# A change to a kernel

A Trainium2 kernel in raw Bass. Each change is traced through the code before it is run; then its result is given, and at the end why.

## The inputs

From the reference program:

~~~python
D_MODEL = 2048
BATCH = 1
SEQ = 256
DEPTH = 1
RET_HEADS = 4
RET_HEAD_DIM = 256
RET_WIDTH = RET_HEADS * RET_HEAD_DIM
RET_CHUNK = 128
RET_ROPE_THETA = 10000.0
MOBA_HEADS = 8
MOBA_HEAD_DIM = 128
MOBA_WIDTH = MOBA_HEADS * MOBA_HEAD_DIM
MOBA_BLOCK = 256
MOBA_TOPK = 3
MOBA_Q_CHUNK = 64
ROPE_THETA = 500000.0
ROT_DIM = MOBA_HEAD_DIM // 4
D_FF = 5632
CONV_WIDTH = 3
EPS = 1e-6
IN_SIZES = (RET_WIDTH, RET_WIDTH, RET_WIDTH, RET_WIDTH,
            MOBA_WIDTH, MOBA_WIDTH, MOBA_WIDTH,
            D_MODEL, D_MODEL)
IN_TOTAL = sum(IN_SIZES)
BRANCH_WIDTH = 1024
N_BRANCH = 3
A_HEADS = 8
A_KV_HEADS = 2
A_HEAD_DIM = 128
A_WIDTH = A_HEADS * A_HEAD_DIM
IDX_HEADS = 16
IDX_DIM = 64
TOPK_MAX = 256
IDX_SCALE = (IDX_DIM ** -0.5) * (IDX_HEADS ** -0.5)
A_SCALE = A_HEAD_DIM ** -0.5
B_HEADS = 8
B_Q_RANK = 512
B_KV_RANK = 256
B_NOPE = 128
B_ROPE = 64
B_QK_DIM = B_NOPE + B_ROPE
B_V = 128
B_WIDTH = B_HEADS * B_V
B_SCALE = B_QK_DIM ** -0.5
ROPE_THETA_2 = 10000.0
def setup_inputs(seed=0):
    out = dict(first_inputs(seed))
    for name, value in second_inputs(seed + 1).items():
        if name != "x":
            out[name + "_2"] = value
    return out
def setup_inputs(seed=0):
    import zlib
    import numpy as np
    out = dict(_drawn_inputs(seed))
    spreads = {}
    factors = {'ret_norm_w': 3.061,
     'conv_b': 6.304,
     'norm_g_2': 5.932,
     'mem_norm_g_2': 8.0,
     'a_q_norm_g_2': 8.0,
     'a_k_norm_g_2': 8.0,
     'b_q_lat_norm_g_2': 8.0,
     'b_kv_lat_norm_g_2': 8.0,
     'b_q_norm_g_2': 8.0,
     'b_k_norm_g_2': 8.0,
     'c_q_norm_g_2': 8.0,
     'c_k_norm_g_2': 8.0}
    for name, (base, spread) in spreads.items():
        noise = np.random.default_rng([zlib.crc32(name.encode()), seed]).standard_normal(out[name].shape)
        drawn = base * np.exp(spread * noise) if base else spread * noise
        out[name] = __import__('jax').numpy.asarray(drawn.astype(out[name].dtype))
    for name, factor in factors.items():
        out[name] = (out[name] * factor).astype(out[name].dtype)
    return out
~~~

## The kernel

This version passes the check below. Parts that the changes do not touch are left out, as marked.

~~~python
from contextlib import ExitStack
import concourse.bass as bass
import numpy as np
from concourse import mybir
F32 = mybir.dt.float32
F32R = mybir.dt.float32r
I32 = mybir.dt.int32
ALU = mybir.AluOpType
ACT = mybir.ActivationFunctionType
AX_X = mybir.AxisListType.X
ds = bass.ds
P = 128
D = 2048
# ... lines 14 to 16 left out
CH = 512
GK = 2
KT = D // P
RING = 4
# ... lines 21 to 25 left out
NCH = D // CH
GD = KT // GK
GW = W // P // GK
FB = FF // CH
FT = CH // P
NFT = 2 * FF // P
CAUS = 3 * P
LASTA = 400
BUCKETS, REL_HEADS = 32, 8
NBIAS = NCH * 3
POSN = 64 + S
PHASES = [
    ("moba_proj", 6 * GD, 6), ("ret_proj", 8 * GD, 8), ("merge_moba", NCH * (GD + GW), 2 * NCH),
    ("gates_ret", NCH * GD, NCH), ("up_ret", NCH * GW, NCH), ("out1", NCH * GD, NCH), ("mem0", GD, 1),
    ("ffn", (FB * 3 - 1) * GD, 0), ("mem1", GD, 1), ("ffn_down", GD, 0), ("mem2", 2 * GD, 2),
    ("c_proj", 4 * GD, 4), ("a_proj", 8 * GD, 8), ("b_proj", 3 * GD, 3),
    ("gates_b0", GD, 1), ("merge_c", NCH * (GD + GW), 2 * NCH), ("b_up", 3 * 2 + 4, 7), ("gates_b1", GD, 1),
    ("merge_a", NCH * (GD + GW), 2 * NCH), ("gates_b", 2 * GD, 2), ("up_b", NCH * GW, NCH), ("out2", NCH * GD, NCH)]
GROUP0, PROD0 = {}, {}
_g = _n = 0
for _name, _groups, _prods in PHASES:
    GROUP0[_name], PROD0[_name] = _g, _n
    _g, _n = _g + _groups, _n + _prods
GROUPS = _g
MOBA0, RET0, C0, A0, B0, HEADS = 0, 8, 12, 16, 24, 32
PAR = {}
def _columns(table, *widths):
    at = 0
    for name, n in widths:
        table[name] = (at, n)
        at += n
    return at
# ... lines 58 to 64 stand in the diff
    c = np.zeros((P, NCON + 4 * CAUS), np.float32)
    def put(name, value):
        o, n = CON[name]
        c[:, o:o + n] = np.asarray(value, np.float32).reshape(-1, n)
    i = np.arange(P)
    tri = i[None, :] <= i[:, None]
    put("ident", np.eye(P))
    put("mask", np.concatenate([np.where(tri, 0, NEG), np.zeros((P, P)), np.where(tri, 0, NEG)], 1))
    decay = np.zeros((P, 4, CAUS))
    for h in range(4):
        lg = np.log1p(-np.exp2(-5.0 - h))
        own = np.where(tri, np.exp(lg * np.maximum(i[:, None] - i[None, :], 0)), 0)
        across = np.exp(lg * (i[:, None] + 1.0)) * np.exp(lg * (P - 1.0 - i[None, :]))
        decay[:, h] = np.concatenate([own.T, across.T, own.T], 1) / 16.0
    c[:, NCON:] = decay.reshape(P, -1)
    pos = np.arange(S, dtype=np.float32)
    def angles(theta, dim):
        inv = np.float32(theta) ** (-np.arange(0, dim, 2, dtype=np.float32) / np.float32(dim))
        return (pos[:, None] * inv[None, :].astype(np.float32)).astype(np.float32).astype(np.float64)
    a = angles(10000.0, 256).reshape(T, P, P).transpose(1, 0, 2)
    put("rcos", np.cos(a).reshape(P, -1))
    put("rsin", np.sin(a).reshape(P, -1))
    a = angles(500000.0, 32).reshape(T, P, 16).transpose(1, 0, 2).reshape(P, 1, -1).repeat(2, 1)
    put("mcos", np.cos(a).reshape(P, -1))
    put("msin", np.sin(a).reshape(P, -1))
    inv = (1.0 / (np.float32(10000.0) ** (np.arange(0, 64, 2, dtype=np.float32) / np.float32(64)))).astype(np.float32)
    put("freq", inv)
    n = np.arange(1, 4096)
    large = 16 + (np.log(n.astype(np.float32) / np.float32(16)) / np.float32(np.log(8.0)) * np.float32(16)).astype(np.int32)
    bucket = np.where(n < 16, n, np.minimum(large, 31))
    low = np.array([-3.0e9] + [n[bucket >= b][0] for b in range(1, 32)], np.float32)
    high = np.append(low[1:], np.float32(3.0e9))
# ... lines 97 to 99 left out
    put("half", np.full(32, -0.5))
    put("hpi", np.pi / 2)
    return c
class At:
    def __init__(self, base, i=0, per=0):
        self.base, self.i, self.per = base, i, per
    def count(self, k=0):
        return self.base + k + self.i * self.per if self.per else self.base + k
    def slot(self, k):
        return (self.base + k) % RING
    def turn(self, k):
        n = (self.base + k) // RING
        return n + self.i * (self.per // RING) if self.per else n
class Chain:
    def __init__(self, wait, sem):
        self.wait, self.sem, self.total, self.k, self.i, self.per = wait, sem, 0, 0, 0, 0
# ... lines 116 to 124 left out
def build(nc, x_in, mem_in, w_stream, params, final_w, pos_pack, constants, out):
    with ExitStack() as ctx:
        def sem(name):
            return ctx.enter_context(nc.semaphore(name))
# ... lines 129 to 136 left out
        KB = 1024
        at_x, at_ht, at_pa, at_pb, at_u2 = take(16 * KB), take(32 * KB), take(36 * KB), take(16 * KB), take(16 * KB)
        at_u0, at_u1 = take(16 * KB), take(16 * KB)
        X = sb("X", [P, T, D], F32, at_x)
        HT = sb("HT", [P, KT, 2, S], F32R, at_ht)
# ... lines 142 to 146 left out
        MEMT = sb("MEMT", [P, KT, 2, S], F32R, at_pb)
# ... lines 148 to 165 left out
        BIAS = sb("BIAS", [P, REL_HEADS, CAUS], F32, at_u2)
# ... lines 167 to 185 left out
        RAW = sb("RAW", [P, RING, GK, CH], F32, take(16 * KB))
        WH = sb("WH", [P, RING, GK, CH], F32R, take(16 * KB))
        WL = sb("WL", [P, RING, GK, CH], F32R, take(16 * KB))
        CONST = sb("CONST", [P, NCON], F32, take(4 * NCON // 32 * 32 + 32))
        PARAM = sb("PARAM", [P, NPAR], F32, take(4 * NPAR // 32 * 32 + 32))
# ... lines 191 to 201 left out
        M8 = sb("M8", [P, T, 8], F32, take(64))
        assert cursor[0] <= nc.sbuf_usable_end
        PS = ctx.enter_context(nc.psum_tensor("PS", [P, 8, 512], F32))
        bias_scratch = nc.dram_tensor("bias_scratch", (64, 3, 32, P), F32, kind="Internal").ap()
        x_scratch = nc.dram_tensor("x_scratch", (S, D), F32, kind="Internal").ap()
        def con(name, rows=P):
            o, n = CON[name]
            return CONST[0:rows, o:o + n]
        def par(name, k=0, n=1):
            o = k + PAR[name][0]
            return PARAM[:, ds(o, n)]
        def gate_chunk(col):
            return SGX[:, ds(col * T, T * CH)].rearrange("p (t n) -> p t n", t=T)
        ident = con("ident")
        IK, IW, KV_LAT, KPE = slice(0, 64), 64, slice(80, 336), slice(336, 400)
        PB_KV, PB_Z, PB_KPE = slice(512, 768), 768, slice(768 + W, 768 + W + 64)
        def rows(dram):
            return dram.rearrange("(t p) d -> p t d", p=P)
        raw_landed = [sem(f"raw_landed{s}") for s in range(RING)]
        hi_split = sem("hi_split")
        lo_split = sem("lo_split")
        group_used = sem("group_used")
        prod_free = sem("prod_free")
        ffn_free = sem("ffn_free")
        ffn_copied = sem("ffn_copied")
        ffn_sum = sem("ffn_sum")
        ffn_conv = sem("ffn_conv")
        ffn_silu = sem("ffn_silu")
        ffn_prod = sem("ffn_prod")
        ffn_hi = sem("ffn_hi")
        ffn_lo = sem("ffn_lo")
# ... lines 233 to 238 stand in the diff
        attn_loaded = sem("attn_loaded")
        par_loaded = sem("par_loaded")
        pos_loaded = sem("pos_loaded")
        norm_ms = sem("norm_ms")
        norm_rstd = sem("norm_rstd")
        norm_rows = sem("norm_rows")
        x_sq = sem("x_sq")
        tr_done = sem("tr_done")
        tr_hi = sem("tr_hi")
        tr_lo = sem("tr_lo")
        qk_raw = sem("qk_raw")
        qk_ms = sem("qk_ms")
        qk_fixed = sem("qk_fixed")
        qk_tr = sem("qk_tr")
        qkt_ready = sem("qkt_ready")
        scores = sem("scores")
        maxima = sem("maxima")
        probs = sem("probs")
        pt_done = sem("pt_done")
        pt_ready = sem("pt_ready")
        pv_done = sem("pv_done")
        o_ms = sem("o_ms")
        o_rstd = sem("o_rstd")
        o_rows = sem("o_rows")
        ot_done = sem("ot_done")
        ot_hi = sem("ot_hi")
        head_out = sem("head_out")
        gate_ready = sem("gate_ready")
        merged_ready = sem("merged_ready")
        rel_hi = sem("rel_hi")
        rel_lo = sem("rel_lo")
# ... lines 270 to 278 left out
        mem_loaded = sem("mem_loaded")
        fw_loaded = sem("fw_loaded")
        x_done = sem("x_done")
        x_stored = sem("x_stored")
        x_back = sem("x_back")
        idx_fixed = sem("idx_fixed")
        idx_tr = sem("idx_tr")
        idx_ready = sem("idx_ready")
        idx_dots = sem("idx_dots")
        idx_relu = sem("idx_relu")
        idx_sum = sem("idx_sum")
        sel_ready = sem("sel_ready")
        a_ms = sem("a_ms")
        bq_sq = sem("bq_sq")
        bk_sq = sem("bk_sq")
        bq_ms = sem("bq_ms")
        bk_ms = sem("bk_ms")
        lat_ms = sem("lat_ms")
        lat_rstd = sem("lat_rstd")
        lat_rows = sem("lat_rows")
        half_done = sem("half_done")
        out_ready = sem("out_ready")
        out_stored = sem("out_stored")
        dve_chain = sem("dve_chain")
        pool_chain = sem("pool_chain")
        act_chain = sem("act_chain")
        pool_held = sem("pool_held")
        block = ctx.enter_context(nc.Block())
        MOBA = dict(d=[128], causal=True, dv=128, scale=128 ** -0.5, u=1)
        RET = dict(d=[128, 128], causal=True, dv=256, scale=None, u=0)
        CMEM = dict(d=[128, 128], causal=False, dv=256, scale=256 ** -0.5, u=0)
        ASP = dict(d=[128], causal=True, dv=128, scale=128 ** -0.5, u=1)
# ... lines 311 to 317 stand in the diff
        TOPK_AT = 2 * PAIRS + 2
        def h3_tiles(p):
            return range(3 * p - 26 if p > 9 else 0, min(3 * p - 23, KT)) if p >= 9 else ()
        def merged_tiles(p):
            c, r = p // GW - 1, p % GW
            return [4 * c + 2 * (r - 1), 4 * c + 2 * (r - 1) + 1] if r in (1, 2) and c >= 0 else []
        @block.sync
        def _(sp):
# ... lines 326 to 335 stand in the diff
                    load(None, ds(r * RING + s, 1), s)
            for g in range(GROUPS // RING * RING, GROUPS):
                sp.wait_ge(lo_split, g + 1 - RING)
                load(g, ds(g, 1), g % RING)
        @block.gpsimd
        def _(pool):
            def hold(sem, value):
                pool.wait_ge(sem, value)
                pool.sem_inc(pool_held, 1)
            ch = Chain(hold, pool_chain)
            link = ch.link
            def rstd(n, ready, done_sem, value, ms=MS):
                hold(ready, value)
                link(pool.tensor_tensor(ms[:, 0:n], ms[:, 0:n], con("eps")[:, 0:n], ALU.add))
                ins = pool.tensor_tensor(ms[:, 0:n], ms[:, 0:n], con("half")[:, 0:n], ALU.pow)
                if done_sem is None:
                    link(ins)
                else:
                    ins.then_inc(done_sem, 1)
            def rotate(x1, x2, cos, sin, t1, t2, last_sem):
                link(pool.tensor_tensor(t1, x2, sin, ALU.mult))
                link(pool.tensor_tensor(t2, x1, sin, ALU.mult))
                link(pool.tensor_tensor(x1, x1, cos, ALU.mult))
# ... lines 359 to 365 stand in the diff
            with pool.Fori(0, 8) as h:
                ch.enter(h, 7)
                H = At(MOBA0, h, 1)
                hold(qk_tr, H.count(1))
                link(pool.tensor_copy(QK[:, 0, :, 0:P], MQKV[:, :, ds(h * P, P)]))
                link(pool.tensor_copy(QK[:, 1, :, 0:P], MQKV[:, :, ds(h * P + W, P)]))
                v = JK[:, 0:128].rearrange("p (z a t d) -> p z a t d", z=2, a=2, t=T)
                tab = [con(n).rearrange("p (a t d) -> p a t d", a=2, t=T) for n in ("mcos", "msin")]
                rotate(QK[:, :, :, 0:16], QK[:, :, :, 16:32], tab[0], tab[1], v[:, 0], v[:, 1], qk_fixed)
            ch.leave(8)
            hold(prod_free, 2 + 6 + 4)
            cos = con("rcos").rearrange("p (t d) -> p t d", t=T)
            sin = con("rsin").rearrange("p (t d) -> p t d", t=T)
            tmp = JK[:, 0:256].rearrange("p (t d) -> p t d", t=T)
            with pool.Fori(0, 4) as h:
                ch.enter(h, 2 * 5 + 1 + 1)
                H = At(RET0, h, 1)
                hold(qk_tr, H.count(1))
                for a in range(2):
                    x1 = PA[:, :, ds(h * 256 + a * W, P)]
                    x2 = PA[:, :, ds(h * 256 + (a * W + P), P)]
                    y1, y2 = QK[:, a, :, 0:P], QK[:, a, :, P:256]
                    link(pool.tensor_tensor(y1, x1, cos, ALU.mult))
                    link(pool.tensor_tensor(tmp, x2, sin, ALU.mult))
                    link(pool.tensor_tensor(y1, y1, tmp, ALU.subtract))
                    link(pool.tensor_tensor(y2, x2, cos, ALU.mult))
                    link(pool.tensor_tensor(tmp, x1, sin, ALU.mult))
                    ins = pool.tensor_tensor(y2, y2, tmp, ALU.add)
                    if a:
                        ins.then_inc(qk_fixed, 1)
                    else:
                        link(ins)
                hold(o_ms, At(0, h, 1).count(1))
                link(pool.tensor_tensor(MS[:, 0:2], MS[:, 0:2], con("eps")[:, 0:2], ALU.add))
                pool.tensor_tensor(MS[:, 0:2], MS[:, 0:2], con("half")[:, 0:2], ALU.pow).then_inc(o_rstd, 1)
            ch.leave(4)
            hold(head_out, RET0 + 4 + 1)
            hold(pos_loaded, 32)
            with pool.Fori(0, NCH) as i:
                for seg in range(3):
                    hold(dist_used, At(seg + 1, i, 3).count())
# ... lines 407 to 413 left out
            hold(x_stored, 16 * NCH)
            hold(prod_free, 2 + PROD0["a_proj"])
            with pool.Fori(0, 4) as h:
                ch.enter(h, 3)
                hold(qk_tr, At(C0, h, 1).count(1))
# ... lines 419 to 424 left out
            hold(prod_free, 2 + PROD0["b_proj"])
            hold(head_out, C0 + 4 + 1)
            link(pool.tensor_copy(QK[:, 1, :, 0:64], PAC[:, 7, :, IK]))
            pool.tensor_copy(QK[:, 1, :, 64:P], PAC[:, 7, :, IK]).then_inc(idx_fixed, 1)
            with pool.Fori(0, 2) as i:
                for p in range(4):
                    hold(idx_tr, At(1 + p, i, 4).count())
                    src = PAC[:, ds(i + 5, 1), :, p * P:(p + 1) * P].rearrange("p a t d -> p (a t) d")
                    pool.tensor_copy(QK[:, 0, :, 0:P], src).then_inc(idx_fixed, 1)
            def inverse_roots(ms):
                eps, half = [con(n)[:, 0:ms.shape[1] * ms.shape[2]].rearrange("p (t h) -> p t h", t=ms.shape[1])
                             for n in ("eps", "half")]
                link(pool.tensor_tensor(ms, ms, eps, ALU.add))
                link(pool.tensor_tensor(ms, ms, half, ALU.pow))
            hold(lat_ms, 1)
            link(pool.tensor_tensor(MS[:, 0:4], MS[:, 0:4], con("eps")[:, 0:4], ALU.add))
            pool.tensor_tensor(MS[:, 0:4], MS[:, 0:4], con("half")[:, 0:4], ALU.pow).then_inc(lat_rstd, 1)
            hold(a_ms, 1)
            inverse_roots(MST[:, 0])
            inverse_roots(MST[:, 1, :, 0:2])
            with pool.Fori(0, 2) as kv:
                for r in range(4):
                    hold(qk_tr, At(A0 + r, kv, 4).count(1))
# ... lines 448 to 453 left out
            hold(bq_ms, 1)
            hold(rope_ready, 1)
            inverse_roots(MST[:, 0])
            hold(bk_ms, 1)
            link(pool.tensor_tensor(MST[:, 1], MST[:, 1], MS[:, 4:6].unsqueeze(2).broadcast_to([P, T, 8]), ALU.add))
            inverse_roots(MST[:, 1])
            with pool.Fori(0, 8) as h:
                ch.enter(h, 1 + 1 + 5)
                hold(qk_tr, At(B0, h, 1).count(1))
# ... lines 463 to 473 left out
        def _(pe):
# ... lines 475 to 477 left out
            def rows_product(g, n, j, q, nq, left, cols=CH):
                pair = 2 * (n % 2)
                def body(slot):
                    for kk in range(GK):
                        k = q * GK + kk
                        for t in range(T):
                            hi, lo = left[:, k, 0, t * P:(t + 1) * P], left[:, k, 1, t * P:(t + 1) * P]
                            o = PS[:, pair + t, 0:cols]
                            pe.matmul(o, hi, WH[:, slot, kk, 0:cols], start=k == 0, stop=False)
                            pe.matmul(o, hi, WL[:, slot, kk, 0:cols], start=False, stop=False)
                            ins = pe.matmul(o, lo, WH[:, slot, kk, 0:cols], start=False, stop=k == nq * GK - 1)
                    return ins
                group(g, j, body)
            def product(g, n, j, nq, left, steps=None, before=None, cols=CH):
                pe.wait_ge(prod_free, n.count(1))
                for q in range(nq):
                    if before:
                        before(j + q)
                    rows_product(g, n.base, j + q, q, nq, left, cols)
# ... lines 497 to 511 left out
            def transposes(name, src, ks):
                for k in ks:
                    at = TR[name] + k
                    if at >= 4:
                        pe.wait_ge(tr_lo, at - 3)
                    for t in range(T):
                        ins = pe.transpose(PS[:, 4 + at % 4, t * P:(t + 1) * P], src[:, t, k * P:(k + 1) * P], ident)
                    ins.then_inc(tr_done, 1)
            def as_it_arrives(name, src):
                def before(q):
                    for k in pairs_ahead(q):
                        if k % FT == 0:
                            pe.wait_ge(x_first[k // FT], 16)
                    transposes(name, src, pairs_ahead(q))
# ... lines 526 to 536 left out
            def head_scores(br, H):
                pe.wait_ge(qkt_ready, H.count(1))
                last = len(br["d"]) - 1
                if br is RET:
                    for s, cols in enumerate((slice(0, S), slice(S, CAUS))):
                        for c in range(2):
                            ins = pe.matmul(PS[:, 6, cols], QKT[:, 1, c, s * P:(s + 1) * P], QKT[:, 0, c, s * P:S],
# ... lines 544 to 550 left out
                    for c, n in enumerate(br["d"]):
                        ins = pe.matmul(PS[:, 6, col:col + keys], QKT[0:n, 0, c, t * P:(t + 1) * P],
                                        QKT[0:n, 1, c, 0:keys], start=c == 0, stop=c == last)
                    col += keys
                ins.then_inc(scores, 1)
            def head_probs(br, H):
                pe.wait_ge(probs, H.count(1))
                for b in range(3 if br["causal"] else 4):
                    ins = pe.transpose(PS[:, 7, b * P:(b + 1) * P], PR[:, b * P:(b + 1) * P], ident)
                ins.then_inc(pt_done, 1)
            def head_values(br, H, v):
                pe.wait_ge(pt_ready, H.count(1))
                dv = br["dv"]
                blocks = ([[0], [1, 2]] if br["causal"] else [[0, 1], [2, 3]])
                for t in range(T):
                    for s, b in enumerate(blocks[t]):
                        ins = pe.matmul(PS[:, 4, t * dv:(t + 1) * dv], PT[:, b * P:(b + 1) * P], v(s),
                                        start=s == 0, stop=s == len(blocks[t]) - 1)
                ins.then_inc(pv_done, 1)
            def head_output(br, H):
                pe.wait_ge(o_rows, H.count(1))
                for c in range(br["dv"] // P):
                    for t in range(T):
                        ins = pe.transpose(PS[:, 5, c * S + t * P:c * S + (t + 1) * P], OF[:, t, c * P:(c + 1) * P], ident)
                ins.then_inc(ot_done, 1)
            def head_steps(br, H, v, at=(0, 1, 3, 4, 6), parts=2):
                return dict(zip(at, (lambda: head_transpose(br, H, parts), lambda: head_scores(br, H), lambda: head_probs(br, H),
                                     lambda: head_values(br, H, v), lambda: head_output(br, H))))
            pe.sem_inc(qk_tr, 1)
            pe.sem_inc(idx_tr, 1)
            pe.sem_inc(bias_done, 2)
            def warm_up(n):
# ... lines 583 to 597 stand in the diff
                pe.wait_ge(lo_split, 1)
                for kk, t, o in tiles:
                    ins = pe.matmul(o, HT[:, kk, 0, t * P:(t + 1) * P], WL[:, 0, kk, :], start=False, stop=False)
                ins.then_inc(group_used, 1)
            pe.wait_ge(warm_ready, 1)
            warm_up(9)
            pe.wait_ge(con_loaded, 16)
            first_group()
            arriving = as_it_arrives("h1", X)
            for q in range(1, GD):
                arriving(q)
                rows_product(At(0), 0, q, q, GD, HT)
            product(At(0), At(1), GD, GD, HT)
            product_loop("moba_proj", 3, [(GD, HT)] * 2, first=1)
            def moba_step(i, p):
                for r in range(2):
                    h = i * 2 + r
                    st = head_steps(MOBA, At(MOBA0 + r, i, 2), lambda s: MQKV[:, s, ds(h * P + 2 * W, P)], (2, 3, 5, 6, 7))
                    if p - 8 * r in st:
                        st[p - 8 * r]()
            product_loop("ret_proj", 4, [(GD, HT)] * 2, moba_step)
            def ret_step(i, p):
                st = head_steps(RET, At(RET0, i, 1), lambda s: PA[:, s, ds(i * 256 + 2 * W, 256)], (4, 5, None, 7, 10))
                if p in st:
                    st[p]()
            product_loop("merge_moba", NCH, [(GD, HT), (GW, U[1])], ret_step)
            def bias_step(i, p):
                if p not in BIAS_AT:
                    return
                k = At(BIAS_AT.index(p), i, len(BIAS_AT))
                pe.wait_ge(onehot, k.count(1))
# ... lines 629 to 644 left out
            def out_steps(name, chunks_before):
# ... lines 646 to 649 left out
                def before(p):
                    if p in (0, 6):
                        pe.wait_ge(tr_lo, TR[name] + (12 if p == 0 else KT))
# ... lines 653 to 659 left out
            def out1_steps(p):
                steps(p)
                if 4 <= p < 4 + KT:
# ... lines 663 to 665 left out
            pe.wait_ge(tr_lo, TR["mem"] + KT)
            straight("mem0", 1, GD, MEMT, mem0_steps)
            def ffn_up(g, u, j, before=None, products_before=None):
                half = 4 * (u.base % 2)
                pe.wait_ge(ffn_free, u.count(1))
                for q in range(GD):
                    if before:
                        before(q)
                    def body(slot):
                        late = q == 0 and products_before is not None
                        for fs in ((2, 3), (0, 1)) if late else (range(FT),):
                            if late and 0 in fs:
                                pe.wait_ge(prod_free, 2 + products_before)
                            for kk in range(GK):
                                k = q * GK + kk
                                for f in fs:
                                    pe.matmul(PS[:, half + f, :], WH[:, slot, kk, f * P:(f + 1) * P], HT[:, k, :, :],
                                              start=k == 0, stop=False, skip_group_check=True)
                                for f in fs:
                                    ins = pe.matmul(PS[:, half + f, 0:S], WL[:, slot, kk, f * P:(f + 1) * P], HT[:, k, 0, :],
                                                    start=False, stop=k == KT - 1, skip_group_check=True)
                        return ins
                    group(g, j + q, body)
            def ffn_down(g, u, j, blk, products_before=None):
                for c in range(NCH):
# ... lines 691 to 697 left out
                    for q in range(2):
                        def body(slot):
                            for kk in range(GK):
                                k = q * GK + kk
                                for t in range(T):
                                    hi, lo = ACTT[:, k, 0, t * P:(t + 1) * P], ACTT[:, k, 1, t * P:(t + 1) * P]
                                    o = PS[:, 4 * (v.base % 2) + 2 * (c % 2) + t, :]
                                    pe.matmul(o, hi, WH[:, slot, kk, :], start=k == 0, stop=False)
                                    pe.matmul(o, hi, WL[:, slot, kk, :], start=False, stop=False)
                                    ins = pe.matmul(o, lo, WH[:, slot, kk, :], start=False, stop=k == FT - 1)
# ... lines 708 to 731 left out
            pe.wait_ge(tr_lo, TR["h3"] + KT)
# ... lines 733 to 738 left out
            for m, cols in ((0, CH), (1, LASTA)):
                product(At(GROUP0["a_proj"] + 6 * GD), At(PROD0["a_proj"] + 6 + m), m * GD, GD, HT,
                        lambda p: c_step(3, p), None, cols)
            def index_step(_, p):
# ... lines 743 to 750 left out
                elif p % 2 == 0 and 0 < p // 2 <= PAIRS:
# ... lines 752 to 754 left out
                    for j in range(2):
                        q = slice(64 * j, 64 * j + 64)
# ... lines 757 to 795 left out
            def last_body(slot):
                for t in range(T):
                    for kk in range(GK):
                        k = (GD - 1) * GK + kk
                        hi, lo = HT[:, k, 0, t * P:(t + 1) * P], HT[:, k, 1, t * P:(t + 1) * P]
                        o = PS[:, 2 * (n.base % 2) + t, :]
                        pe.matmul(o, hi, WH[:, slot, kk, :], start=False, stop=False)
                        pe.matmul(o, hi, WL[:, slot, kk, :], start=False, stop=False)
                        ins = pe.matmul(o, lo, WH[:, slot, kk, :], start=False, stop=kk == GK - 1)
# ... lines 805 to 809 left out
        def _(act):
            ch = Chain(act.wait_ge, act_chain)
            link = ch.link
            def split(g, j):
                act.wait_ge(raw_landed[g.slot(j)], g.turn(j) * 16 + 16)
                if g.per or g.base + j >= RING:
                    act.wait_ge(group_used, g.count(j + 1 - RING))
                act.activation(WH[:, g.slot(j)], RAW[:, g.slot(j)], ACT.Copy).then_inc(hi_split, 1)
            def evacuate(n, end, dst):
                act.wait_ge(group_used, end)
                pair = 2 * (n.base % 2)
                act.activation(dst, PS[:, pair:pair + 2, :], ACT.Copy).then_inc(prod_free, 1)
            def evacuations(name, g, i, p, per_iter, dst, func=ACT.Copy, x_scale=False):
# ... lines 823 to 836 left out
            def project(name, iters, dst, steps=None, links=0, first=0, func=ACT.Copy):
# ... lines 838 to 853 left out
            def transposed(name, dst, ks, gain):
                for k in ks:
                    at = TR[name] + k
                    act.wait_ge(tr_done, at + 1)
                    act.activation(dst[:, k, 0, :], PS[:, 4 + at % 4, 0:S], ACT.Copy,
                                   scale=par(gain, k) if gain else 1.0).then_inc(tr_hi, 1)
            def head_transpose(br, H, gains, parts=2):
                act.wait_ge(qk_tr, H.count(2))
                for a in range(parts):
                    whole = len(set(br["d"])) == 1 and not gains
                    for c, n in enumerate([P] if whole else br["d"]):
                        w = S * len(br["d"]) if whole else S
                        dst = QKT[:, a].rearrange("p c s -> p (c s)")[0:n, c * S:c * S + w]
                        ins = act.activation(dst, PS[0:n, 4 + a, c * S:c * S + w], ACT.Copy,
                                             scale=par(gains[a], c) if gains and c < PAR[gains[a]][1] else 1.0)
                ins.then_inc(qkt_ready, 1)
            def head_exp(br, H, M):
                act.wait_ge(maxima, M.count(1))
                cut = P if br["causal"] else S
                end = CAUS if br["causal"] else 2 * S
                act.activation(PR[:, 0:cut], SC[:, 0:cut], ACT.Exp, bias=NM[:, 0:1], accum_out=RS[:, 0:1])
                act.activation(PR[:, cut:end], SC[:, cut:end], ACT.Exp, bias=NM[:, 1:2], accum_out=RS[:, 1:2]).then_inc(probs, 1)
            def head_probs(br, H):
                act.wait_ge(pt_done, H.count(1))
                n = CAUS if br["causal"] else 512
                act.activation(PT[:, 0:n], PS[:, 7, 0:n], ACT.Copy).then_inc(pt_ready, 1)
            def head_output(br, H, h):
                act.wait_ge(ot_done, H.count(1))
                nd = br["dv"] // P
                for c in range(nd):
                    dst = U[br["u"]][:, ds(h * nd + c, 1), 0, :]
                    ins = act.activation(dst, PS[:, 5:6, c * S:(c + 1) * S], ACT.Copy,
                                         scale=par("ret", h * nd + c) if br is RET else 1.0)
                ins.then_inc(ot_hi, 1)
            def head_squares(br, N):
                act.wait_ge(qk_raw, N.count(1))
                d = sum(br["d"])
                mean_squares([(QK[:, a, t, 0:d], MS[:, 2 * a + t:2 * a + t + 1]) for a in range(2) for t in range(T)],
                             float(d) ** -0.5, qk_ms, JK[:, 0:d])
# ... lines 893 to 900 stand in the diff
            act.sem_inc(bias_copied, 1)
            act.sem_inc(bias_stored, 16)
# ... lines 903 to 909 stand in the diff
                for j in range(SPLIT_FIRST[q - 1] + 1, SPLIT_FIRST[q] + 1):
                    split(At(0), j)
                transposed("h1", HT, pairs_ahead(q), "attn")
            g = At(GROUP0["moba_proj"])
            for p in range(GD - 1, 2 * GD):
# ... lines 915 to 921 stand in the diff
                if p in (GD, GD + 1):
# ... lines 923 to 928 stand in the diff
                if p in (GD + 3, 2 * GD - 1):
                    c = p // GD if p > GD + 3 else 0
                    act.wait_ge(norm_rstd, 1)
                    act.wait_ge(group_used, g.count((c + 1) * GD))
                    scaled_by_x(MQKV[:, :, c * CH:(c + 1) * CH], 2 * c, ACT.Copy).then_inc(prod_free, 1)
            act.wait_ge(par_loaded, 16)
            act.activation(REL[:, 0, :], par("rel", 0, 32), ACT.Copy).then_inc(rel_hi, 1)
            act.wait_ge(ang_ready, 1)
            act.wait_ge(tables_loaded, 16)
            for a in range(2):
                act.activation(ROPE[:, 1, a], ANG[:, 0], ACT.Sin)
                ins = act.activation(ROPE[:, 0, a], ANG[:, 1], ACT.Sin, scale=-1.0, bias=con("hpi"))
            ins.then_inc(rope_ready, 1)
            project("moba_proj", 3, lambda c: MQKV[:, :, ds(c, CH)], first=1)
            def moba_step(i, p):
                for r in range(2):
                    st = head_steps(MOBA, At(MOBA0 + r, i, 2), At(r, i, 2), i * 2 + r, None, (2, 3, 5, 7))
                    if p - 8 * r in st:
                        st[p - 8 * r]()
            project("ret_proj", 4, lambda c: PA[:, :, ds(c, CH)], moba_step)
            act.wait_ge(prod_free, 2 + PROD0["merge_moba"])
            act.activation(PA[:, :, 3 * W:4 * W], PA[:, :, 3 * W:4 * W], ACT.Silu).then_inc(gate_ready, 1)
            def merge(name, iters, chunks, links=0, steps=None):
                per = chunks * (GD + GW)
                with act.Fori(0, iters) as i:
                    ch.enter(i, links)
                    g = At(GROUP0[name], i, per)
                    for p in range(per):
                        split(g, p + RING)
                        if steps:
                            steps(i, p)
# ... lines 960 to 982 left out
            def bias_step(i, p):
# ... lines 984 to 989 left out
                act.activation(BE[:].rearrange("p (b q) s -> p b (q s)", b=2), PS[0:64, 4:6, :], ACT.Copy).then_inc(bias_copied, 1)
# ... lines 991 to 993 left out
            act.dma_start(MEMR[:], rows(mem_in)).then_inc(mem_loaded, 16)
            project("gates_ret", 2, gate_chunk, bias_step, func=ACT.Sigmoid)
            for p in range(NCH * GW):
# ... lines 997 to 999 left out
                if p % GW == 1:
                    cols = slice(p // GW * CH, (p // GW + 1) * CH)
                    act.dma_start(X[:, :, cols], rows(x_in)[:, :, cols]).then_inc(x_loaded, 16)
# ... lines 1003 to 1008 left out
            def chunk_squares(c):
# ... lines 1010 to 1012 left out
                for t in range(T):
                    ins = act.activation(JUNK[:, t, c * CH:(c + 1) * CH], X[:, t, c * CH:(c + 1) * CH], ACT.Square,
                                         scale=D ** -0.5, accum_out=MSC[:, t, c:c + 1])
                return ins
            for p in range(NCH * GD):
# ... lines 1018 to 1022 left out
                if 4 <= p < 4 + KT:
# ... lines 1024 to 1034 left out
            def up_copy(u, end, f, tile):
# ... lines 1036 to 1038 left out
                act.activation(FC[:, f, :], PS[:, 4 * (u.base % 2) + f, 0:S], ACT.Copy).then_inc(ffn_copied, 1)
# ... lines 1040 to 1042 left out
            def block_hi(blk, end):
# ... lines 1044 to 1046 left out
                act.activation(ACTT[:, :, 0, :], FP[:], ACT.Copy).then_inc(ffn_hi, 1)
# ... lines 1048 to 1078 left out
            for p in range(2 * GD):
                g = At(GROUP0["mem2"])
                split(g, p + RING)
                if p == 0:
                    act.wait_ge(x_done, 1)
                    mean_squares([(X[:, t, :], MS[:, t:t + 1]) for t in range(T)], D ** -0.5, norm_ms)
                if p in (4, 5):
                    act.wait_ge(x_done, p - 2)
                    ins = act.activation(PS[:, 4:8, :].rearrange("p b n -> p (b n)"), X[:, p - 4, :], ACT.Square,
# ... lines 1088 to 1092 left out
                if p >= 8 and p % 2 == 0:
                    cols = slice((p // 2 - 4) * CH, (p // 2 - 3) * CH)
                    act.dma_start(rows(x_scratch)[:, :, cols], X[:, :, cols]).then_inc(x_stored, 16)
# ... lines 1096 to 1129 left out
            def index_step(p):
                if p % 2 and p // 2 < PAIRS:
                    act.wait_ge(idx_tr, p // 2 + 2)
                    if p == 1:
                        act.activation(QKT[:, 1, 0, :], PS[:, 5, 0:S], ACT.Copy)
                    act.activation(QKT[:, 0, 0, :], PS[:, 4, 0:S], ACT.Copy).then_inc(idx_ready, 1)
# ... lines 1136 to 1183 left out
            def square_q(c):
                act.wait_ge(prod_free, 2 + n0 + c + 1)
                cols = slice(c * CH, (c + 1) * CH)
                return act.activation(SQQ[:, :, cols], QB[:, :, cols], ACT.Square, scale=scale)
# ... lines 1188 to 1215 left out
            act.dma_start(X[:], rows(x_scratch)).then_inc(x_back, 16)
# ... lines 1217 to 1220 left out
            for p in range(NCH * GD):
# ... lines 1222 to 1225 left out
                if p % GD == GD - 1:
                    c = p // GD
                    act.wait_ge(out_ready, c + 1)
                    for t in range(T):
                        if c == NCH - 1:
                            act.wait_ge(out_ready, c + 1 + t)
                        act.dma_start(rows(out)[:, t, c * CH:(c + 1) * CH], X[:, t, c * CH:(c + 1) * CH]).then_inc(out_stored, 16)
# ... lines 1233 to 1235 left out
        def _(dve):
            ch = Chain(dve.wait_ge, dve_chain)
            link = ch.link
            def split(g, j):
                dve.wait_ge(hi_split, g.count(j + 1))
                s = g.slot(j)
                dve.tensor_tensor(WL[:, s], RAW[:, s], WH[:, s].bitcast(F32), ALU.subtract).then_inc(lo_split, 1)
# ... lines 1243 to 1248 left out
            def scaled_rows(dst, src, t, gain=None, cols=slice(0, D), inv=MS):
                if gain is None:
                    return dve.tensor_scalar(dst[:, t, cols], src[:, t, cols], inv[:, t:t + 1], None, ALU.mult)
                return dve.scalar_tensor_tensor(out=dst[:, t, cols], in0=src[:, t, cols], scalar=MS[:, t:t + 1],
                                                in1=gain, op0=ALU.mult, op1=ALU.mult)
            def rows_by_halves(n):
                dve.wait_ge(norm_rstd, n)
                for cols in (slice(0, D // 2), slice(D // 2, D)):
                    for t in range(T):
                        ins = scaled_rows(ROWS, X, t, cols=cols)
                    ins.then_inc(norm_rows, 1)
            def transposed(name, dst, ks, gain):
                for k in ks:
                    at = TR[name] + k
                    dve.wait_ge(tr_hi, at + 1)
# ... lines 1264 to 1325 left out
            dve.wait_ge(attn_loaded, 16)
            transposed("h1", HT, pairs_ahead(0)[0:2], "attn")
            split(At(0), 0)
            transposed("h1", HT, pairs_ahead(0)[2:], "attn")
            split(At(0), 1)
            for q in range(1, GD):
                for j in range(SPLIT_FIRST[q - 1] + 1, SPLIT_FIRST[q] + 1):
                    split(At(0), j)
                transposed("h1", HT, pairs_ahead(q), "attn")
# ... lines 1335 to 1338 left out
            dve.wait_ge(tables_loaded, 16)
# ... lines 1340 to 1411 left out
            def up_chunk(name, merged, c):
                n, end = PROD0[name] + c, GROUP0[name] + (c + 1) * GW
                cols = slice(c * CH, (c + 1) * CH)
# ... lines 1415 to 1419 left out
                dve.tensor_tensor(merged[:, :, cols], merged[:, :, cols], gated, ALU.add).then_inc(merged_ready, 1)
# ... lines 1421 to 1431 left out
            def residual(name, p):
# ... lines 1433 to 1435 left out
                o = X[:, :, c * CH:(c + 1) * CH]
                return dve.tensor_tensor(o, PS[:, 2 * (n % 2):2 * (n % 2) + 2, :], o, ALU.add)
            dve.wait_ge(x_loaded, 16 * NCH)
            for p in range(NCH * GD):
# ... lines 1440 to 1442 left out
                if 4 <= p < 4 + KT:
# ... lines 1444 to 1481 left out
            def down_add(u, end):
                dve.wait_ge(group_used, end)
                half, c0 = 4 * (u.base % 2), 2 * (u.base % 2)
                for c in range(2):
                    o = X[:, :, (c0 + c) * CH:(c0 + c + 1) * CH]
                    ins = dve.tensor_tensor(o, PS[:, half + 2 * c:half + 2 * c + 2, :], o, ALU.add)
# ... lines 1488 to 1533 left out
            for p in range(2 * GD):
                split(At(GROUP0["mem2"]), p + RING)
                if p in (1, 2):
                    dve.wait_ge(norm_rstd, 4)
                    scaled_rows(X, X, p - 1, FINALW[:]).then_inc(x_done, 1)
                if p == 6:
                    dve.wait_ge(norm_rstd, 5)
                    for t in range(T):
                        scaled_rows(ROWS, X, t, inv=MST[:, 0, 0]).then_inc(norm_rows, 1)
                transposed("h3", HT, h3_tiles(p), "norm2")
            for p in range(4 * GD):
                split(At(GROUP0["c_proj"]), p + RING)
                if p in (26, 28):
                    dve.wait_ge(bias_loaded, 128)
                    half = slice((p - 26) * 2, (p - 26) * 2 + 4)
                    dve.tensor_tensor(BIAS[:, half], BIAS[:, half], BIASL[:, half], ALU.add)
# ... lines 1550 to 1560 left out
            halves = [(0, slice(0, P)), (1, slice(P, CAUS))]
            def topk_round(r):
# ... lines 1563 to 1566 left out
                for t, cols in halves:
                    ins = dve.max(M8[:, t, :], src[:, cols])
                link(ins)
                for t, cols in halves:
                    ins = dve.match_replace(left[:, cols], M8[:, t, :], src[:, cols], TAKEN)
# ... lines 1572 to 1574 left out
            for p in range(3 * GD):
                split(At(GROUP0["b_proj"]), p + RING)
                if p % 2 and 3 <= p < TOPK_AT:
                    k = (p - 3) // 2
                    dve.wait_ge(idx_relu, k + 2)
                    for j, src in enumerate((SC, PR)):
                        for t, cols in halves:
                            w = PAC[:, 7, t, IW + 2 * k + j:IW + 2 * k + j + 1]
                            ins = dve.scalar_tensor_tensor(out=PT[:, cols], in0=src[:, cols], scalar=w, in1=PT[:, cols],
# ... lines 1584 to 1594 left out
            for p in range(GD):
# ... lines 1596 to 1604 left out
                if p in (5, 6):
                    half = BIAS[:, (p - 5) * 4:(p - 4) * 4]
                    dve.tensor_tensor(half, half, SC[:, 0:CAUS].unsqueeze(1).broadcast_to([P, REL_HEADS // 2, CAUS]),
# ... lines 1608 to 1646 left out
            for p in range(NCH * GD):
# ... lines 1648 to 1651 left out
                if p == NCH * GD - 1:
                    c, n = NCH - 1, PROD0["out2"] + NCH - 1
                    for t in range(T):
                        dve.wait_ge(group_used if t else half_done, GROUP0["out2"] + p + 1 if t else 1)
                        o = X[:, t, c * CH:(c + 1) * CH]
# ... lines 1657 to 1661 left out
def groups_of(w):
    k, n = w.shape
    return w.reshape(k // (GK * P), GK, P, n // CH, CH).transpose(3, 0, 2, 1, 4).reshape(n // CH, -1, P, GK * CH)
def lay_out(x):
    w_in, w_in2 = x["w_in"][0], x["w_in_2"][0]
    stream = np.empty((GROUPS, P, GK * CH), np.float32)
# ... lines 1668 to 1736 left out
    for g in range(4):
        rows = slice(32 * g, 32 * g + 32)
        ints[rows, 0:32] = pos[32 * g:32 * g + 32]
        ints[rows, 32:64] = pos[P + 32 * g:P + 32 * g + 32]
# ... lines 1741 to 1743 left out
def kernel(**inputs):
# ... lines 1745 to 1748 left out
    arrays = {"x_in": x["x"].reshape(S, D), "mem_in": x["mem_2"].reshape(S, D), "w_stream": stream, "params": pack,
              "final_w": x["final_norm_w"], "pos_pack": ints, "constants": make_constants()}
# ... lines 1751 to 1757 left out
~~~

## The check

Each version is built for the chip and then run in the instruction-level simulator with its race detector on. The run must end, and the outputs must be finite and agree with the reference within bounds. A version can fail by a data race, a semaphore race, a deadlock, NaN or inf, wrong values, a read of memory that it has not written, or a refusal by the build. The simulator fills memory that was never written with NaN and refuses most reads of bytes that still belong to an earlier tile.

## Change 1, to the kernel above

~~~diff
--- before.py
+++ after.py
@@ -58,7 +58,7 @@
 NPAR = _columns(PAR, ("attn", KT), ("ffn", KT), ("norm2", KT), ("mem", KT), ("ret", 8), ("aq", 1), ("ak", 1),
                 ("lat", 6), ("cq", 2), ("ck", 2), ("bqn", 1), ("bkn", 1), ("brope", 128), ("conv", 4 * NFT), ("rel", 32))
 CON = {}
-NFIRST = P + 32 + 32
+NFIRST = P
 NCON = _columns(CON, ("ident", P), ("eps", 32), ("half", 32), ("mask", CAUS), ("rcos", S), ("rsin", S),
                 ("mcos", 64), ("msin", 64), ("freq", 32), ("lo", 1), ("hi", 1), ("hpi", 1))
 def make_constants():
@@ -233,6 +233,9 @@
         x_first = [sem(f"x_first{c}") for c in range(NCH)]
         x_loaded = sem("x_loaded")
         con_loaded = sem("con_loaded")
+        norm_consts = sem("norm_consts")
+        x_begun = sem("x_begun")
+        half_split = sem("half_split")
         tables_loaded = sem("tables_loaded")
         decay_loaded = sem("decay_loaded")
         warm_ready = sem("warm_ready")
@@ -311,7 +314,7 @@
         BLA = dict(d=[128, 64], causal=True, dv=128, scale=192 ** -0.5, u=2)
         TR = {"h1": 0, "merged1": 16, "mem": 32, "h2": 48, "h3": 64, "lat": 80, "merged2": 86}
         BIAS_AT = (2, 4, 7, 10, 12, 15)
-        SPLIT_FIRST = (1, 2, 3, 5, 6, 7, 8, 11)
+        SPLIT_FIRST = (1, 1, 2, 3, 4, 6, 8, 11)
         def pairs_ahead(q):
             return [k for k in range(2 * q + 2 if q else 0, 2 * q + 4) if k < KT]
         PAIRS = 8
@@ -326,10 +329,14 @@
             stream = w_stream.rearrange("g p (k n) -> g p k n", k=GK)
             def load(g, g_index, slot):
                 sp.dma_start(RAW[:, slot], stream[g_index].rearrange("g p k n -> (g p) k n")).then_inc(raw_landed[slot], 16)
-            for g in range(RING):
-                cols = slice(g * CH, (g + 1) * CH)
-                sp.dma_start(X[:, :, cols], rows(x_in)[:, :, cols]).then_inc(x_first[g], 16)
+            half = CH // 2
+            sp.dma_start(X[:, :, 0:half], rows(x_in)[:, :, 0:half]).then_inc(x_begun, 16)
+            sp.dma_start(X[:, :, half:CH], rows(x_in)[:, :, half:CH]).then_inc(x_first[0], 16)
+            for g in range(1, RING):
                 load(g, ds(g, 1), g)
+                for c in ((), (1,), (), (2, 3))[g]:
+                    cols = slice(c * CH, (c + 1) * CH)
+                    sp.dma_start(X[:, :, cols], rows(x_in)[:, :, cols]).then_inc(x_first[c], 16)
             with sp.Fori(1, GROUPS // RING) as r:
                 for s in range(RING):
                     sp.wait_ge(lo_split, r * RING + (s + 1 - RING))
@@ -359,7 +366,9 @@
                 link(pool.tensor_tensor(x2, x2, cos, ALU.mult))
                 link(pool.tensor_tensor(x1, x1, t1, ALU.subtract))
                 pool.tensor_tensor(x2, x2, t2, ALU.add).then_inc(last_sem, 1)
-            hold(con_loaded, 16)
+            pool.dma_start(PARAM[:, 0:KT], params[:, 0:KT]).then_inc(attn_loaded, 16)
+            pool.dma_start(CONST[:, P:P + 64], constants[:, P:P + 64]).then_inc(norm_consts, 16)
+            hold(norm_consts, 16)
             rstd(2, norm_ms, norm_rstd, 1, XR)
             hold(tables_loaded, 16)
             hold(prod_free, 2 + 6)
@@ -583,15 +592,18 @@
                 for _ in range(n):
                     pe.matmul(PS[:, 3, :], U[1][:, 0, 0, 0:P], U[1][:, 0, :, :], start=True, stop=True)
             def first_group():
-                pe.wait_ge(x_first[0], 16)
-                transposes("h1", X, pairs_ahead(0))
-                warm_up(4)
+                pe.wait_ge(x_begun, 16)
+                transposes("h1", X, pairs_ahead(0)[0:2])
+                warm_up(3)
                 tiles = [(kk, t, PS[:, t, :]) for kk in range(GK) for t in range(T)]
                 pe.wait_ge(prod_free, 1)
-                pe.wait_ge(tr_hi, GK)
-                pe.wait_ge(hi_split, 1)
                 for kk, t, o in tiles:
+                    if t == 0:
+                        pe.wait_ge(tr_hi, kk + 1)
+                        pe.wait_ge(hi_split if kk else half_split, 1)
                     pe.matmul(o, HT[:, kk, 0, t * P:(t + 1) * P], WH[:, 0, kk, :], start=kk == 0, stop=False)
+                pe.wait_ge(x_first[0], 16)
+                transposes("h1", X, pairs_ahead(0)[2:])
                 pe.wait_ge(tr_lo, GK)
                 for kk, t, o in tiles:
                     pe.matmul(o, HT[:, kk, 1, t * P:(t + 1) * P], WH[:, 0, kk, :], start=False, stop=False)
@@ -893,8 +905,8 @@
             def head_steps(br, H, M, h, gains=None, at=(0, 1, 3, 6), parts=2):
                 return dict(zip(at, (lambda: head_transpose(br, H, gains, parts), lambda: head_exp(br, H, M),
                                      lambda: head_probs(br, H), lambda: head_output(br, H, h))))
-            act.dma_start(PARAM[:, 0:KT], params[:, 0:KT]).then_inc(attn_loaded, 16)
             act.dma_start(CONST[:, 0:NFIRST], constants[:, 0:NFIRST]).then_inc(con_loaded, 16)
+            act.dma_start(RAW[:, 0], w_stream.rearrange("g p (k n) -> g p k n", k=GK)[0]).then_inc(raw_landed[0], 16)
             act.sem_inc(prod_free, 2)
             act.wait_ge(warm_ready, 1)
             act.activation(JK[:, 0:2], JK[:, 0:2], ACT.Copy)
@@ -903,7 +915,9 @@
             act.sem_inc(idx_relu, 1)
             act.wait_ge(attn_loaded, 16)
             transposed("h1", HT, pairs_ahead(0)[0:2], "attn")
-            split(At(0), 0)
+            act.wait_ge(raw_landed[0], 16)
+            act.activation(WH[:, 0, 0], RAW[:, 0, 0], ACT.Copy).then_inc(half_split, 1)
+            act.activation(WH[:, 0, 1], RAW[:, 0, 1], ACT.Copy).then_inc(hi_split, 1)
             transposed("h1", HT, pairs_ahead(0)[2:], "attn")
             split(At(0), 1)
             for q in range(1, GD):
@@ -915,7 +929,7 @@
                 if p >= GD:
                     split(g, p + RING)
                 if p == GD - 1:
-                    act.dma_start(CONST[:, NFIRST:NCON], constants[:, NFIRST:NCON]).then_inc(tables_loaded, 16)
+                    act.dma_start(CONST[:, P + 64:NCON], constants[:, P + 64:NCON]).then_inc(tables_loaded, 16)
                     act.dma_start(PARAM[:, KT:], params[:, KT:]).then_inc(par_loaded, 16)
                     act.dma_start(POSI[:], pos_pack[:, POSN:POSN + 2]).then_inc(pos_loaded, 16)
                     act.dma_start(DECAY[:].rearrange("p h n -> p (h n)"), constants[:, NCON:]).then_inc(decay_loaded, 16)
@@ -923,6 +937,7 @@
                     t = p - GD
                     for c in range(NCH):
                         act.wait_ge(x_first[c], 16)
+                    act.wait_ge(x_begun, 16)
                     ins = act.activation(JUNK[:, t, :], X[:, t, :], ACT.Square, scale=D ** -0.5, accum_out=XR[:, t:t + 1])
                     if t:
                         ins.then_inc(norm_ms, 1)
~~~

### Trace

1. Diff in order.
   - `NFIRST` goes from 192 to 128, which narrows the first CONST load.
   - Three semaphores are added: `norm_consts`, `x_begun`, `half_split`.
   - `SPLIT_FIRST` becomes (1,1,2,3,4,6,8,11), which reorders the weight splits on ACT and DVE.
   - SP loads X chunk 0 in two halves. It drops the load of group 0 and interleaves groups 1 to 3 with X chunks 1, 2 and 3.
   - Pool issues the PARAM[:, 0:16] load (`attn_loaded`) and the CONST[:, 128:192] load (`norm_consts`), and holds on the latter.
   - PE `first_group` transposes tiles 0 and 1, issues four hi matmuls with waits per kk, then transposes tiles 2 and 3.
   - ACT loads RAW slot 0 and splits WH slot 0 in two halves. The tables load starts at P + 64. A wait on `x_begun` is added before the squares.

2. Constants. In `CON`, ident is columns 0:128, eps 128:160, half 160:192, mask from 192. The three loads cover 0:128, 128:192 and 192:NCON, with no gap and no overlap. PE reads ident after `pe.wait_ge(con_loaded, 16)`. The first reader of eps and half is Pool's `rstd(2, norm_ms, ...)`, now behind `hold(norm_consts, 16)`. Any other use of `NFIRST`, or an early eps read in left-out lines, cannot be seen.

3. PARAM. Columns 0:16 are "attn". Both readers keep `wait_ge(attn_loaded, 16)`, and Pool issues the load as its first instruction with no wait before it, so no cycle forms. It is a plain fp32-to-fp32 copy, which the Trainium skill allows from GpSimd. The count reaches 16 from this DMA alone.

4. X loads. `half` is 256, so `x_begun` covers columns 0:256 and `x_first[0]` covers 256:512. The tuple gives () at g=1? Indexing `((), (1,), (), (2, 3))[g]` yields (1,) at g=1, () at g=2, (2,3) at g=3. All of chunks 1, 2 and 3 are loaded once, each on its own semaphore.

5. Readers of X. `pairs_ahead(0)` is [0,1,2,3]. Tiles 0 and 1 read columns 0:256 after `pe.wait_ge(x_begun, 16)`. Tiles 2 and 3 read 256:512 after `pe.wait_ge(x_first[0], 16)`. In `as_it_arrives`, k=4 waits `x_first[1]`, k=8 `x_first[2]`, k=12 `x_first[3]`. The ACT squares read all of X. Could they miss the first half? The added `act.wait_ge(x_begun, 16)` stands directly before the activation and so covers it.

6. RAW slot 0. ACT issues the DMA from `w_stream...[0]`, shape [128, 2, 512], into `RAW[:, 0]` of the same shape. Two queues now increment `raw_landed[0]`. Can their increments mix? SP's next load of slot 0 is group 4, behind `sp.wait_ge(lo_split, 1)`. That needs DVE split 0, which needs `hi_split` 1, which follows ACT's `wait_ge(raw_landed[0], 16)`. So the second 16 begins only after the first 16 was waited for, and the later target of 32 is exact.

7. Half split. The first activation writes WH[:, 0, 0] and raises `half_split`; the second writes WH[:, 0, 1] and raises `hi_split`. DVE's `split` waits only on `hi_split` and reads both halves of WH. Both activations are on ACT, whose queue the Trainium skill calls strict FIFO. `head_exp` has the same form: two activations write PR and only the second signals `probs`, with PE reading both parts. Here the first write is ahead of the second on that queue, so its completion is no later. PE waits on both semaphores itself. `hi_split` still counts one per group.

8. PE `first_group`. tiles are (0,0),(0,1),(1,0),(1,1) on banks 0 and 1.
   - kk=0 waits `tr_hi` 1 and `half_split` 1, then reads HT tile 0 and WH[:, 0, 0].
   - kk=1 waits `tr_hi` 2 and `hi_split` 1, then reads tile 1 and WH[:, 0, 1].
   - start is true only for kk=0 in each bank, so kk=1 accumulates.
   - Transposes of tiles 2 and 3 go to banks 6 and 7; ACT and DVE are on banks 4 and 5; `warm_up` writes bank 3. The clear of `has_written` is per bank, so the open sums in banks 0 and 1 survive.

9. Cycle search at the start.
   - ACT: tiles 0 and 1 (tr_done 1, 2), raw 0, the two halves, then tiles 2 and 3 (tr_done 3, 4).
   - PE gives tr_done 1 and 2 first, then needs `half_split` and `hi_split`, both ahead of ACT's wait for tr_done 3.
   - DVE: lo of tiles 0 and 1, split 0, lo of tiles 2 and 3, split 1.
   - PE's `tr_lo` 2 and `lo_split` 1 precede any DVE need for tile 2. Everything advances.

10. The new `SPLIT_FIRST`. q=1 does nothing; q=2: 2; q=3: 3; q=4: 4; q=5: 5,6; q=6: 7,8; q=7: 9,10,11. Splits 2 to 11 are each done once, and the moba loop continues at p+RING = 12, as before. Split j ≥ 4 waits `group_used` j-3.
   - q=4, j=4 needs 1 group.
   - q=5, j=6 needs groups 0 to 2, whose splits 0 to 2 and tiles up to 5 are done.
   - q=6, j=8 needs groups 0 to 4; split 4 came at q=4 and ACT has tiles up to 13.
   - q=7, j=11 needs groups 0 to 7; split 7 came at q=6, and tiles 14 and 15 came at the end of q=6.
   No cycle appears.

11. PE side of that. Group q needs split q, which sits at or before iteration q. PE `arriving(q)` transposes up to tile 2q+3 and waits `tr_lo` 2q, meaning tiles up to 2q-1, processed in iteration q-2. That holds for q=2 to 6. ACT's tiles in iteration q are produced by `arriving(q)`, after group q-1, whose split is done by iteration q-1. For q=6 that is group 5, split at q=5.

12. HT readiness for group q (tiles 2q, 2q+1). In DVE order, tiles of `pairs_ahead(q-1)` precede the splits of iteration q. The old table put split 2 before tiles 4 and 5. The new table has splits 1, 2, 3 and 4 after their tiles; groups 5 (q=5), 6 (q=5) and 7 (q=6) need a look. Split 6 and split 7 precede tiles 12,13 and 14,15, so `lo_split` alone does not cover them. The old table had the same gap from split 2 on, so the cover must be a `tr_lo` wait in left-out lines 526 to 536 or 497 to 511, which depends on tile number and not on the table. Such a wait for 2q+2 is satisfiable: iteration q-1 needs only `group_used` up to 5 at q=7.

13. SP reload: group 4 waits `lo_split` 1, group 8 waits 5. Split 8 at q=6 comes after split 4 at q=4, so RAW slot 0 is refilled in time.

14. Weighing. No printed line gives a race, cycle, missing byte or double use. The riskiest new access is DVE's read of both WH halves after `hi_split` alone, together with RAW slot 0 being filled from two queues. The second is closed by `sp.wait_ge(lo_split, ...)`, and the first by the second activation's `then_inc(hi_split, 1)` behind the first on the one ACT queue. What remains is the unseen `tr_lo` wait. The forecast is a pass.

Verdict before the run: it passes the check (chance of passing: 88 in 100).

### Result

The version passed the check. It also gave the right result on a Trainium2 chip.

## Why change 1 passed

A near version deadlocked:

~~~text
DeadlockException: Deadlock detected!
simulate(): machine quiescent with 19 timeline(s) still parked — deadlock:
  core 0 I-10372: parked on SemWait { wait: SyncWait { sync_type: semaphore, id: 136, ant_name: Some("tr_hi"), wait_mode: sem_ge_imm, wait_value: Some(13), wait_reg: None }, receive_overhead_ns: 7 }
  core 0 I-13031: parked on SemWait { wait: SyncWait { sync_type: semaphore, id: 105, ant_name: Some("lo_split"), wait_mode: sem_ge_reg, wait_value: None, wait_reg: Some("SP_tmp_129") }, receive_overhead_ns: 0 }
[cut]
~~~

From that version to this one:

~~~diff
--- before.py
+++ after.py
@@ -335,6 +335,5 @@
             for g in range(1, RING):
                 load(g, ds(g, 1), g)
-                if g in (1, 3, 4):
-                    c = (0, 1, 0, 2, 3)[g]
+                for c in ((), (1,), (), (2, 3))[g]:
                     cols = slice(c * CH, (c + 1) * CH)
                     sp.dma_start(X[:, :, cols], rows(x_in)[:, :, cols]).then_inc(x_first[c], 16)
~~~

The most fragile place is the hand-written table that spreads the X chunk loads between the weight groups. In `for c in ((), (1,), (), (2, 3))[g]`, g=1 loads chunk 1, g=2 loads none, and g=3 loads chunks 2 and 3. Chunk 0 arrives in two halves, on `x_begun` and `x_first[0]`. Every X-load semaphore that PE waits for therefore gets its 16.

The near version had `if g in (1, 3, 4)` inside `for g in range(1, RING)` with RING 4. There g never reaches 4, so chunk 3 was never loaded and `x_first[3]` stayed at 0. PE meets `pe.wait_ge(x_first[k // FT], 16)` at k=12, in `pairs_ahead(5)`, and stops. Tile 12 is never transposed, so ACT never raises `tr_hi` to 13.

The message shows a park on `tr_hi` with wait value 13. That is `dve.wait_ge(tr_hi, at + 1)` at tile 12, likely on DVE, since the message names no engine. Splits behind it stop too, which fits SP parked on `lo_split`. The PE wait itself is not among the printed lines of the message.

The deciding rule comes from the code: each awaited chunk semaphore needs a load that really executes. This version also gave the right result on the chip. No chip run of the near version is shown.

The trace in hindsight. Step 4 decided it by indexing the tuple for each g and finding "All of chunks 1, 2 and 3 are loaded once". Step 5 tied those loads to PE's waits at k=4, 8 and 12. Step 14 ranked the WH halves and RAW slot 0 as riskiest and passed over the chunk table where the near version broke. Step 12 inferred a `tr_lo` wait from left-out lines; the pass agrees with such cover but does not show the line. Step 7's "its completion is no later" is an inference from queue order; the two WH writes did not show a fault in the simulator or in the chip run.

To carry over. When a load schedule is rewritten as a table indexed by a loop variable, run every trip within the loop's real range and check that each semaphore waited on later gets its load.
